# A change to a kernel

A Trainium2 kernel in Tile. Each change is traced through the code before it is run; then its result is given, and at the end why.

## The inputs

From the reference program:

~~~python
D_MODEL = 2048
BATCH = 1
SEQ = 512
DEPTH = 1
N_HEADS_MLA = 8
Q_LORA_RANK = 512
KV_LORA_RANK = 512
QK_NOPE_DIM = 128
QK_ROPE_DIM = 64
QK_HEAD_DIM = QK_NOPE_DIM + QK_ROPE_DIM
V_HEAD_DIM = 128
MLA_WIDTH = N_HEADS_MLA * V_HEAD_DIM
N_HEADS_SB = 8
SB_HEAD_DIM = 128
SB_WIDTH = N_HEADS_SB * SB_HEAD_DIM
D_FF = -(-8 * D_MODEL // (3 * 256)) * 256
D_IN = Q_LORA_RANK + KV_LORA_RANK + QK_ROPE_DIM + 3 * SB_WIDTH + 2 * D_MODEL
Q_BLOCK = 128
ROPE_THETA = 10000.0
EPS = 1e-6
kernel_name = "hybrid_mla_stickbreaking_gated_block"
_drawn_inputs = setup_inputs
def setup_inputs(seed: int = 0) -> dict:
    key = jax.random.key(seed)
    ks = jax.random.split(key, 24)
    f32 = jnp.float32
    def nrm(k, shape, fan_in):
        return jax.random.normal(k, shape, f32) * (fan_in ** -0.5)
    def gain(k, n):
        return 1.0 + 0.02 * jax.random.normal(k, (DEPTH, n), f32)
    x = jax.random.normal(ks[0], (BATCH, SEQ, D_MODEL), f32)
    c = jax.random.normal(ks[1], (BATCH, D_MODEL), f32)
    offset = jax.random.randint(ks[2], (BATCH, 1), 0, 1024, dtype=jnp.int32)
    positions = offset + jnp.arange(SEQ, dtype=jnp.int32)[None, :]
    return {
        "x": x,
        "c": c,
        "positions": positions,
        "w_ada": nrm(ks[3], (DEPTH, D_MODEL, 6 * D_MODEL), D_MODEL),
        "b_ada": 0.02 * jax.random.normal(ks[4], (DEPTH, 6 * D_MODEL), f32),
        "g_norm1": gain(ks[5], D_MODEL),
        "g_norm2": gain(ks[6], D_MODEL),
        "w_in": nrm(ks[7], (DEPTH, D_MODEL, D_IN), D_MODEL),
        "g_q_latent": gain(ks[8], Q_LORA_RANK),
        "g_kv_latent": gain(ks[9], KV_LORA_RANK),
        "w_uq": nrm(ks[10], (DEPTH, Q_LORA_RANK, N_HEADS_MLA * QK_HEAD_DIM), Q_LORA_RANK),
        "w_ukv": nrm(ks[11], (DEPTH, KV_LORA_RANK, N_HEADS_MLA * (QK_NOPE_DIM + V_HEAD_DIM)), KV_LORA_RANK),
        "g_q_head": gain(ks[12], QK_HEAD_DIM),
        "g_k_head": gain(ks[13], QK_HEAD_DIM),
        "w_proj_mla": nrm(ks[14], (DEPTH, MLA_WIDTH, D_MODEL), MLA_WIDTH),
        "w_proj_sb": nrm(ks[15], (DEPTH, SB_WIDTH, D_MODEL), SB_WIDTH),
        "w_out": nrm(ks[16], (DEPTH, D_MODEL, D_MODEL), D_MODEL),
        "w_ffn_in": nrm(ks[17], (DEPTH, D_MODEL, 2 * D_FF), D_MODEL),
        "w_ffn_out": nrm(ks[18], (DEPTH, D_FF, D_MODEL), D_FF),
    }
def setup_inputs(seed=0):
    import zlib
    import numpy as np
    out = dict(_drawn_inputs(seed))
    spreads = {}
    factors = {'g_norm1': 6.739,
     'g_norm2': 4.083,
     'g_q_latent': 8.0,
     'g_kv_latent': 8.0,
     'g_q_head': 8.0,
     'g_k_head': 8.0}
    for name, (base, spread) in spreads.items():
        noise = np.random.default_rng([zlib.crc32(name.encode()), seed]).standard_normal(out[name].shape)
        drawn = base * np.exp(spread * noise) if base else spread * noise
        out[name] = __import__('jax').numpy.asarray(drawn.astype(out[name].dtype))
    for name, factor in factors.items():
        out[name] = (out[name] * factor).astype(out[name].dtype)
    return out
~~~

## The kernel

This version passes the check below. Parts that the changes do not touch are left out, as marked.

~~~python
import math
from contextlib import ExitStack
import numpy as np
import concourse.bass as bass
import concourse.tile as tile
from concourse import mybir
from concourse._compat import with_exitstack
F32 = mybir.dt.float32
F32R = mybir.dt.float32r
BF16 = mybir.dt.bfloat16
I32 = mybir.dt.int32
AF = mybir.ActivationFunctionType
ALU = mybir.AluOpType
P = 128
T = 512
NT = T // P
D = 2048
KD = D // P
LAT = 512
KL = LAT // P
H = 8
DFF = 5632
FT = DFF // P
FG = FT // 4
# ... lines 25 to 61 left out
        self.tc, self.engine, self.on = tc, engine, False
# ... lines 63 to 90 left out
):
    nc = tc.nc
    vec, act, pe = Ordered(tc, nc.vector), Ordered(tc, nc.scalar), Ordered(tc, nc.tensor)
# ... lines 94 to 96 left out
    wp = ctx.enter_context(tc.tile_pool(name="wp", bufs=3))
# ... lines 98 to 101 left out
    dp = ctx.enter_context(tc.tile_pool(name="dp", bufs=1, space=bass.MemoryType.DRAM))
    pp = ctx.enter_context(tc.tile_pool(name="pp", bufs=1, space=bass.MemoryType.PSUM))
    uid = [0]
    def nm(s):
        uid[0] += 1
        return f"{s}_{uid[0]}"
    def t2(name, dtype=F32, w=T):
        return tp.tile([P, w], dtype, tag="t2", name=nm(name))
    gpark = [dp.tile([P, T], F32, name=f"gpark_{g}") for g in range(NE + NF)]
    ypark = [dp.tile([P, T], F32, name=f"ypark_{g}") for g in range(H)]
    xpark = [dp.tile([P, T], F32, name=f"xpark_{g}") for g in range(KD)]
    onesw = ep.tile([P, T], F32, name="onesw")
    nc.gpsimd.memset(onesw, 1.0)
    PSB = {"mm": 3, "s": 2, "t": 2, "y": 1}
    def ps(tag, w=T):
        return pp.tile([P, w], F32, tag=tag, name=nm("ps_" + tag), bufs=PSB[tag])
# ... lines 118 to 123 left out
    ident = consts[:, 0:P]
# ... lines 125 to 138 left out
    vec.tensor_copy(identb, ident)
# ... lines 140 to 146 left out
    def sync_dma(dst, src):
        tc.keep_in_program_order(nc.sync.dma_start(dst, src))
    def load(src, w=2048):
        raw = rp.tile([P, w], F32, tag="raw", name=nm("raw"))
        sync_dma(raw, src)
        return raw
    def split_w(raw, a, b):
        hi = wp.tile([P, b - a], F32R, tag="whi", name=nm("whi"), bufs=3)
        lo = wp.tile([P, b - a], F32R, tag="wlo", name=nm("wlo"), bufs=3)
        act.copy(hi, raw[:, a:b])
        vec.tensor_tensor(lo, raw[:, a:b], hi.bitcast(F32), ALU.subtract)
        return hi, lo
    def split_t(src, name):
        hi = t2(name + "h", F32R)
        lo = t2(name + "l", F32R)
        act.copy(hi, src)
        vec.tensor_tensor(lo, src, hi.bitcast(F32), ALU.subtract)
# ... lines 164 to 173 left out
    def step(fn, src=None, w=0, a=0, b=0):
        steps.append((fn, src, w, a, b))
    chunk_now = [None, None]
    def fetch(s):
        fn, src, w, a, b = s
        if chunk_now[0] is not src:
            chunk_now[0], chunk_now[1] = src, load(src, w)
# ... lines 181 to 198 left out
    cb = ep.tile([P, D], F32, name="cb")
    cps = []
    ctags = ("mm", "mm", "mm", "s")
    for i in range(D // T):
        cr = t2("crow")[0:1, :]
        nc.scalar.dma_start(cr, c_d[:, i * T:(i + 1) * T])
# ... lines 205 to 210 left out
    def ada_tile(name, j, src):
        ada_part(name, j, src)
# ... lines 213 to 216 left out
    def ada_part(name, j, src):
        raw = load(src)
# ... lines 219 to 227 left out
    for k in range(KD):
        t = t2("xt")
        sync_dma(t, xT[k * P:(k + 1) * P, :])
# ... lines 231 to 241 left out
    def diag_cols(r, c0):
# ... lines 243 to 246 left out
        for part in (rh, rl):
            dg = t2("diag", F32R)
            for t in range(NT):
                vec.tensor_scalar(dg[:, t * P:(t + 1) * P], ident, part[:, t:t + 1], None, ALU.mult)
# ... lines 251 to 255 left out
    def colsum(o, sq, first=True, last=True):
        for t in range(NT):
            pe.matmul(o[:, t:t + 1], sq[:, t * P:(t + 1) * P], ones[:, 0:1],
                             start=first and t == 0, stop=last, skip_group_check=True)
    def rstd_row(o, n, between=None):
# ... lines 261 to 263 left out
        if between:
            between()
# ... lines 266 to 268 left out
        act.copy(r, o)
# ... lines 270 to 285 left out
    def norm_tile(src, rstd, gs, sh, name):
        t = t2("nt")
        vec.scalar_tensor_tensor(t, src, gs, rstd, ALU.mult, ALU.mult)
# ... lines 289 to 322 left out
    vec.on = act.on = True
# ... lines 324 to 333 left out
    for i in range(D // T):
        act.copy(cb[:, i * T:(i + 1) * T], cps[i])
# ... lines 336 to 339 left out
    def between():
        vec.scalar_tensor_tensor(ada["gs1"][:, 0:1], ada["gs1"][:, 0:1], 1.0, col(C_G1), ALU.add, ALU.mult)
        ada_part("sh1", 0, w_ada[0])
    st["rstd1"] = rstd_row(o, D, between)
    vec.tensor_tensor(xt[0], xt[0], st["rstd1"], ALU.mult)
    h = []
    def make_h(k, early=False):
# ... lines 347 to 349 left out
        if not early:
# ... lines 351 to 363 left out
    LTAG = ("t", "t", "s", "s", "mm", "mm", "mm", "y")
# ... lines 365 to 373 left out
    def lat_half():
        st["part"] = []
        for m in range(8):
            t = t2("part")
            (act.copy if m % 2 else vec.tensor_copy)(t, st["lat"][m])
# ... lines 379 to 402 left out
    def gate_mm(g, half, w, start, stop):
        if start:
            gate_part[g] = ps("mm")
        dense(gate_part[g], h, 8, 8 * half, KD, w, start=start, stop=stop)
    def gate_save_half(g):
        t = t2("gpart")
        act.copy(t, gate_part[g])
# ... lines 410 to 441 left out
        vec.on = act.on = False
# ... lines 443 to 459 left out
    def kpe_mm(half, w):
        if half == 0:
            st["kpe"] = ps("mm")
# ... lines 463 to 492 left out
    def kpe_done():
        kr_raw, kpe_sq = rope(st.pop("kpe"), col(C_GKR))
        for j in range(2):
# ... lines 496 to 498 left out
            act.copy(hi[v], kr_raw[v])
            vec.tensor_tensor(x[v], kr_raw[v], hi[v].bitcast(F32), ALU.subtract)
            act.copy(x[z], kr_raw[z])
# ... lines 502 to 507 left out
    def transposes(src, n, pt, i, pr):
        o = ps("t")
        for c in range(n):
            pe.transpose(o[:, c * P:(c + 1) * P], src[:, c * P:(c + 1) * P], ident)
        off = (i - 2 * pr) * P
        ov = o[:, 0:n * P].rearrange("p (c q) -> p c q", q=P)
        for j0 in range(0, n, 2):
# ... lines 515 to 518 left out
            act.copy(hv, ov[:, j0:j1])
# ... lines 520 to 534 left out
    def evac_v(banks):
        out = []
        for b in banks:
            hi, lo = t2("vh", F32R), t2("vl", F32R)
            act.copy(hi, b)
# ... lines 540 to 543 left out
    def gap(n=1):
        for _ in range(n):
# ... lines 546 to 584 left out
    def att_av(hd, pr):
# ... lines 586 to 589 left out
        if pr == 1:
            if hd.key[0] == "a":
                y = t2("y")
                act.copy(y, hd.y)
                nc.scalar.dma_start(ypark[hd.key[1]], y)
            else:
                y_sb[hd.key[1]] = split_t(hd.y, "yb")
            hd.y = None
    def mla_q(hd, w):
        p = ps("mm")
# ... lines 600 to 609 left out
    def mla_k(hd, w):
        p = ps("mm")
# ... lines 612 to 615 left out
    def mla_v(w, b):
        bank = ps("mm")
        for t in (2 * b, 2 * b + 1):
            for kk in range(KL):
                mm3(bank[:, (t % 2) * 256:(t % 2 + 1) * 256], sl(st["ckv"][kk], t * P, (t + 1) * P),
                    sl(w, kk * 256, (kk + 1) * 256), kk == 0, kk == KL - 1)
        return evac_v([bank])[0]
    def mla_rope_q(w):
        p = ps("mm")
        dense(p, st["cq"], KL, 0, KL, w)
        st["rps"] = p
    def mla_rope_fin():
        raw, sq = rope(st.pop("rps"), col(C_GQR))
        qr = []
        for j in range(2):
            q = t2("qr", F32R)
            v, z = halves[j], halves[1 - j]
            act.copy(q[v], raw[v])
# ... lines 634 to 637 left out
    def mla_chunk(w):
        src = w_mla[:, moff[0]:moff[0] + w]
        moff[0] += w
        return src
    src = mla_chunk(512)
    step(mla_rope_q, src, 512, 0, 512)
# ... lines 644 to 646 left out
    def gate_fill(n):
        for _ in range(n):
# ... lines 649 to 651 left out
            if st.get("fhalf", 0) == 0:
# ... lines 653 to 661 left out
    for hh in range(H):
        hd = Head()
        hd.key, hd.j = ("a", hh), hh % 2
# ... lines 665 to 667 left out
        last = hh == H - 1
# ... lines 669 to 671 left out
        else:
            sw = 1024 if last else 1536
        src = mla_chunk(sw)
# ... lines 675 to 679 left out
        step(qk, src, sw, 0, 1024)
# ... lines 681 to 684 left out
        if hd.j == 0:
# ... lines 686 to 688 left out
            step(v_part, src, sw, 1024, 2048)
        elif not last:
            step(mla_rope_q, src, sw, 1024, 1536)
# ... lines 692 to 702 left out
        else:
            gate_fill(1)
            if not last:
# ... lines 706 to 709 left out
    if st.get("fhalf", 0):
# ... lines 711 to 746 left out
    def sb_qk(hd, nme, half, w):
        if half == 0:
            st["sbp"] = ps("mm")
# ... lines 750 to 753 left out
    def sb_v(hd, c, w):
        if c == 0:
            st["vb"] = [ps("mm"), ps("mm")]
        for t in range(NT):
            for kk in range(4):
                k = 4 * c + kk
                mm3(st["vb"][t // 2][:, (t % 2) * 256:(t % 2 + 1) * 256], sl(h[k], t * P, (t + 1) * P),
                    sl(w, kk * 256, (kk + 1) * 256),
# ... lines 762 to 766 left out
    for hp in range(H // 2):
        vt = []
        for j in range(2):
            hd = Head()
            hd.key = ("b", 2 * hp + j)
# ... lines 772 to 791 left out
    def gate_get(g):
        if g in parked and g not in sgt:
            s = t2("sg")
            sync_dma(s, parked[g])
            sgt[g] = s
    y_mla = []
    def y_back(i):
        if i < H:
            y = t2("yl")
            sync_dma(y, ypark[i])
# ... lines 802 to 804 left out
    def merge(b, m, w):
# ... lines 806 to 810 left out
        p = ps("mm")
# ... lines 812 to 834 left out
    def out_half(m, half, w):
        if half == 0:
            st["xr"] = t2("xr")
            sync_dma(st["xr"], xT[m * P:(m + 1) * P, :])
            st["op"] = ps("mm")
# ... lines 840 to 875 left out
    def last_sum(th):
# ... lines 877 to 882 left out
        r = rsqrt_cols(ms, D, 2)
        st["dgh"] = t2("diag")
        for t in range(2):
            vec.tensor_scalar(st["dgh"][:, t * P:(t + 1) * P], ident, r[:, t:t + 1], None, ALU.mult)
    def last_row(th):
        o = ps("y")
        pe.matmul(o[:, 0:256], ones, st.pop("dgh")[:, 0:256], start=True, stop=True)
        act.copy(st["rstd2"][:, half_cols(th)], o[:, 0:256])
# ... lines 891 to 897 left out
        gs, sh = ada["gs2"][:, k:k + 1], ada["sh2"][:, k:k + 1]
        t = x1[k][:, c]
        vec.scalar_tensor_tensor(t, t, gs, st["rstd2"][:, c], ALU.mult, ALU.mult)
        name = ((1, 1), (1, 2), (2, 1), (2, 2))[2 * th + k // 8]
        if name != (2, 1):
            x = t2("x", F32R)
            act.activation(x[:, 0:256], t, AF.Identity, bias=sh)
            vec.scalar_tensor_tensor(x[:, 256:512], t, sh, x[:, 0:256].bitcast(F32), ALU.add, ALU.subtract)
            X[name, k % 8] = x[:, 0:256], x[:, 256:512], x
        act.activation(t, t, AF.Identity, bias=sh)
    def sums(a, b, put):
        lo, hi = slice(0, 256), slice(256, 512)
        s12, s34 = t2("s12"), t2("s34")
        vec.tensor_tensor(s12[:, lo], b[:, hi], a[:, hi], ALU.subtract)
        vec.scalar_tensor_tensor(s12[:, hi], s12[:, lo], -1.0, a[:, lo], ALU.mult, ALU.subtract)
        put(1, split_t(s12, "x12"))
        vec.tensor_tensor(s34[:, lo], a[:, lo], a[:, hi], ALU.subtract)
        vec.scalar_tensor_tensor(s34[:, hi], b[:, lo], -1.0, s12[:, hi], ALU.mult, ALU.subtract)
        put(3, split_t(s34, "x34"))
    def x_sums(j):
        def put(i, pair):
            h_, l_ = pair
            X[i, j] = h_[:, 0:256], l_[:, 0:256]
            X[i + 1, j] = h_[:, 256:512], l_[:, 256:512]
        sums(x1[j], x1[j + 8], put)
        x1[j] = x1[j + 8] = None
    def last_a(w):
        xr = t2("xr")
        sync_dma(xr, xT[LM * P:(LM + 1) * P, :])
        x1.append(xr)
        st["lw"] = [w]
        st["lp"] = [ps("mm"), ps("mm")]
        st["rstd2"] = t2("rstd")
        last_mm(0, range(0, 8))
    def last_b(w):
        st["lw"].append(w)
        ep_cm.__exit__(None, None, None)
        rp_cm.__exit__(None, None, None)
        st["rp2"] = ctx.enter_context(tc.tile_pool(name="rp2", bufs=10, reuse_waits="tile"))
        ffn_begin()
        vec.on = act.on = pe.on = True
        last_mm(0, range(8, 16))
        last_evac(0)
        last_mm(1, range(0, 5))
        last_sum(0)
        last_mm(1, range(5, 10))
        last_row(0)
        last_mm(1, range(10, 16))
        last_evac(1)
        vec.on = act.on = False
        st["lw"] = None
    step(last_a, w_out_f[LM], 2048, 0, 1024)
    step(last_b, w_out_f[LM], 2048, 1024, 2048)
    raws = {}
    BLOCK = {"11": (0, 0), "21": (1, 0), "12": (0, 1), "22": (1, 1),
             "T3": (0, 1)}
    def raw_src(key):
        stage, g, blk, j = key
        kh, col_ = BLOCK[blk]
        if stage == "b":
            q, g = g
            return (w_ff2[g * 4 + 2 * q + col_].rearrange("p (m h x) -> p m h x", m=4, h=2)[:, :, kh], False)
        kp = kh * 4 + j
        if g == 0:
            return w_ff0[kp].rearrange("p (x u c) -> p x u c", u=2, c=P)[:, :, col_], True
        src = w_ff1[(g - 1) * 8 + col_:g * 8:2, :, kp * 256:(kp + 1) * 256]
        return src.rearrange("m p x -> p m x"), False
    def raw_load(key):
        if key in raws:
            return
        r = st["rp2"].tile([P, 1024], F32, tag="raw2", name=nm("raw2"))
        src, km = raw_src(key)
        sync_dma(r.rearrange("p (a b) -> p a b", b=128 if km else 256), src)
        raws[key] = r
    def raw_add(key, onto):
        src, km = raw_src(key)
        nc.gpsimd.dma_start(raws[onto].rearrange("p (a b) -> p a b", b=128 if km else 256), src,
                            accum_op=ALU.add)
    def kmc(key, ap):
        if key[0] == "a" and key[1] == 0:
# ... lines 978 to 1015 stand in the diff
    made = {}
    cur = {"load": 0, "add": 0, "make": 0}
    pieces = []
    def add_piece(args, use):
        pieces.append(args)
        ev.append((len(pieces) - 1, use))
    def add_do(fn):
        ev.append((None, fn))
# ... lines 1024 to 1031 stand in the diff
                    piece_add(*pieces[cur["add"]])
                    cur["add"] += 1
                made[cur["make"]] = piece_make(*pieces[cur["make"]])
                cur["make"] += 1
    def run_ev():
        for i, fn in ev:
            if i is None:
                fn()
            else:
                ahead_to(i, 2, 6)
                fn(made.pop(i))
    def ffn_begin():
        ahead_to(0, 0, 3)
    def prod_mm(bank, hl, w, kk, first, last):
        wh, wl = w
        cs = slice(kk * 512, kk * 512 + 512)
        xh, xl = hl[:2]
        for t in range(2):
            mm3(bank[t], (xh[:, t * P:(t + 1) * P], xl[:, t * P:(t + 1) * P]), (wh[:, cs], wl[:, cs]),
                first, last, skip_group_check=True)
    def tb(*tags):
        return [ps(t) for t in tags]
    def ffn_in_early(g, i):
        G = groups.setdefault(g, {})
        prod = ("E1", "E2")[i]
        for j in range(KD // 4):
            def use(w, j=j):
                if i == j == 0:
                    G["A"] = tb(*(("s", "s"), ("t", "t"))[g % 2])
                for kk in range(2):
                    prod_mm(G["A"], X[PROD[prod][0], 2 * j + kk], w, kk, i == 0 and j == 0 and kk == 0,
                            i == 1 and j == KD // 4 - 1 and kk == 1)
            add_piece(("a", g, prod, j), use)
        def out():
            for t in range(2):
                x = t2(("p1", "s1")[i])
                act.activation(x, G["A"][t], (AF.Copy, AF.Silu)[i])
                if g > 0:
                    nc.gpsimd.dma_start(epark[g, i, t], x)
                else:
                    G[("p1", "s1")[i], t] = x
        add_do(out)
    def ffn_in_group(g, early):
        G = groups.setdefault(g, {})
        n = KD // 4
        def fetch_early(name):
            for t in range(2):
                G[name, t] = t2(name)
                sync_dma(G[name, t], epark[g, ("p1", "s1").index(name), t])
        def product(prod, bank, start, stop):
            def use(w, j):
                if j == 0 and start:
                    G[bank] = tb(*{"A": ("s", "s"), "B": ("t", "t"), "C": ("mm", "mm"), "D": ("mm", "y")}[bank])
                for kk in range(2):
                    prod_mm(G[bank], X[PROD[prod][0], 2 * j + kk], w, kk, start and j == 0 and kk == 0,
                            stop and j == n - 1 and kk == 1)
            for j in range(n):
                add_piece(("a", g, prod, j), lambda w, j=j: use(w, j))
        def both(fn):
            add_do(lambda: [fn(t) for t in range(2)])
        def before_d(t):
            if t == 0:
                G["D"] = tb("mm", "y")
            act.copy(G["D"][t], G["p1", t] if early else G["A"][t])
            if early:
                del G["p1", t]
        def after_p5(t):
            G["z", t] = t2("z")
            act.copy(G["z", t], G["B"][t])
        def after_p6(t):
            if t == 0:
                G["C"] = tb("mm", "mm")
            act.copy(G["C"][t], G["D"][t])
            G["u", t] = t2("u")
            act.copy(G["u", t], G["D"][t])
        def after_p3(t):
            u = G["u", t]
            vec.tensor_tensor(u, u, G["B"][t], ALU.add)
        def after_p7(t):
            z = G["z", t]
            vec.tensor_tensor(z, z, G["C"][t], ALU.add)
        def after_p2(t):
            if early:
                s = G.pop(("s1", t))
            else:
                s = t2("silu")
                act.activation(s, G["A"][t], AF.Silu)
            vec.tensor_tensor(s, s, G.pop(("u", t)), ALU.mult)
            G["a1", t] = s
        def after_p4(t):
            s = t2("silu2")
# ... lines 1123 to 1150 stand in the diff
             for g in range(1, NPRE) for i in range(2) for t in range(2)}
    apark = [dp.tile([P, 7 * T], F32, name=f"apark_{i}") for i in range(2 * FG)]
    yraw = {}
    def pk(i, a, n, part):
        return apark[i].rearrange("p (a h x) -> p a h x", h=2, x=256)[:, a:a + n, part]
    def park(i, a, pair):
        for part, t in enumerate(pair):
            nc.gpsimd.dma_start(pk(i, a, 2, part), t.bitcast(F32).rearrange("p (a x) -> p a x", a=2))
    def back(src, j, o):
        for b in range(2):
            for t in range(2):
                c = j + 2 * b
                pe.matmul(o[:, b * 256 + t * P:b * 256 + (t + 1) * P], src[t][:, c * P:(c + 1) * P], ident,
                          start=b == t == 0, stop=b == t == 1, is_transpose=True, skip_group_check=True)
    def act_back1(g):
        src = [groups[g].pop(("a1", t)) for t in range(2)]
        for j in range(2):
            o = ps(("mm", "y")[j])
            back(src, j, o)
            y = t2("y1")
            act.copy(y, o)
            park(2 * g + j, 0, split_t(y, "y1"))
            yraw[g, j] = y
    def act_back2(g):
        src = [groups[g].pop(("a2", t)) for t in range(2)]
        lo, hi = slice(0, 256), slice(256, 512)
        ss = []
        for j in range(2):
            o = ps(("mm", "y")[j])
            back(src, j, o)
            y2 = t2("y2")
            act.copy(y2, o)
            y1 = yraw.pop((g, j))
            x = t2("x22", F32R)
            act.copy(x[:, 0:256], y2[:, 256:512])
            s12, s34 = t2("s12"), t2("s34")
            vec.tensor_tensor(s12[:, lo], y2[:, hi], y2[:, lo], ALU.subtract)
            vec.scalar_tensor_tensor(s12[:, hi], s12[:, lo], -1.0, y1[:, lo], ALU.mult, ALU.subtract)
            vec.tensor_tensor(s34[:, lo], y1[:, lo], y2[:, lo], ALU.subtract)
            vec.scalar_tensor_tensor(s34[:, hi], y1[:, hi], -1.0, s12[:, hi], ALU.mult, ALU.subtract)
            vec.tensor_tensor(x[:, 256:512], y2[:, 256:512], x[:, 0:256].bitcast(F32), ALU.subtract)
            nc.gpsimd.dma_start(apark[2 * g + j].rearrange("p (a x) -> p a x", x=T)[:, 2], x.bitcast(F32))
            ss.append((s12, s34))
# ... lines 1194 to 1199 stand in the diff
    add_do(first_norms)
    def mark_banks():
        for o in tb("mm", "mm", "mm", "y"):
            pe.matmul(o, onesr, X[(1, 1), 0][2], start=True, stop=True)
    for g in range(0, NPRE, 2):
        for i in range(2):
            ffn_in_early(g, i)
            ffn_in_early(g + 1, i)
    for g in range(FG):
        ffn_in_group(g, g < NPRE)
    def at_product(n, fn):
        i = next(i for i, e in enumerate(ev) if e[0] == n)
        ev.insert(i, (None, fn))
    def second_norms(k):
        norm2(k, 1)
        norm2(k + 8, 1)
        x_sums(k)
    at_product(4, mark_banks)
    at_product(1, lambda: last_sum(1))
    at_product(2, lambda: last_row(1))
# ... lines 1220 to 1286 stand in the diff
                    add_do(lambda i=i: out_tile(q, 0, i, (1,), ("s", "t", "s", "t")[i]))
            if prod == "P1" and ci == q == 0:
# ... lines 1289 to 1311 stand in the diff
            m = 4 * (2 * q + col_) + i
            xres[m] = t2("xo")
            sync_dma(xres[m], xpark[m])
    def out_tile(q, col_, i, rows, tag):
        m = 4 * (2 * q + col_) + i
        o = ps(tag)
# ... lines 1318 to 1324 stand in the diff
        (nc.gpsimd if q == 0 or rows[-1] == 0 else nc.sync).dma_start(outT[m * P:(m + 1) * P, cs], xr[:, cs])
    for ci in range(len(CH)):
        for q in range(2):
            ffn_out_chunk(ci, q)
    run_steps()
    run_ev()
def _km(w):
    k, m = w.shape
    return w.reshape(k // P, P, m // P, P)
def _mmajor(w):
    t = _km(w)
    return np.ascontiguousarray(t.transpose(2, 1, 0, 3)).reshape(w.shape[1] // P, P, -1)
def _pack(inputs):
    a = {k: np.asarray(v) for k, v in inputs.items()}
    f = {}
    f["xT"] = np.ascontiguousarray(a["x"][0].T)
    f["pos"] = np.ascontiguousarray(a["positions"].reshape(1, T))
    colsT = lambda v: v.reshape(-1, P).T
    gq, gk = a["g_q_head"][0], a["g_k_head"][0]
    dup = lambda v: np.concatenate([v, v])[:, None]
    f["cols"] = np.ascontiguousarray(np.concatenate([
        colsT(a["b_ada"][0]), colsT(a["g_norm1"][0]), colsT(a["g_norm2"][0]),
        colsT(a["g_q_latent"][0]), colsT(a["g_kv_latent"][0]),
        gq[:128, None], gk[:128, None], dup(gq[128:]), dup(gk[128:])], axis=1))
    f["consts"] = _consts()
    f["c"] = np.ascontiguousarray(a["c"].reshape(1, D))
    f["w_ada"] = np.ascontiguousarray(a["w_ada"][0].T).reshape(6 * KD, P, D)
    wi = a["w_in"][0]
    lat = _km(wi[:, :8 * P]).reshape(8, 2, P, 8, P)
    f["w_lat"] = np.ascontiguousarray(lat.transpose(0, 2, 1, 3, 4)).reshape(8, P, 2048)
    kpe = wi[:, 1024:1088]
    f["w_kpe"] = _mmajor(np.concatenate([kpe, kpe], axis=1))[0]
    uq = a["w_uq"][0].reshape(LAT, H, 192)
    ukv = a["w_ukv"][0].reshape(LAT, H, 256)
    lin = lambda w: _km(w).transpose(1, 0, 2, 3).reshape(P, -1)
    ropew = [lin(np.concatenate([uq[:, i, 128:], uq[:, i + 1, 128:]], axis=1)) for i in range(0, H, 2)]
    parts = [ropew[0]]
    for hp in range(H // 2):
        h0, h1 = 2 * hp, 2 * hp + 1
        parts += [lin(uq[:, h0, :128]), lin(ukv[:, h0, :128]),
                  lin(np.concatenate([ukv[:, h0, 128:], ukv[:, h1, 128:]], axis=1)),
                  lin(uq[:, h1, :128]), lin(ukv[:, h1, :128])]
        if hp < H // 2 - 1:
            parts.append(ropew[hp + 1])
    f["w_mla"] = np.ascontiguousarray(np.concatenate(parts, axis=1))
    sq, sk, sv = (wi[:, 1088 + i * 1024:1088 + (i + 1) * 1024] for i in range(3))
    sqm, skm = _mmajor(sq), _mmajor(sk)
    parts = []
    for hp in range(H // 2):
        v = lin(sv[:, hp * 256:(hp + 1) * 256])
        parts += [sqm[2 * hp], skm[2 * hp], v[:, :2048], v[:, 2048:], sqm[2 * hp + 1], skm[2 * hp + 1]]
    f["w_sb"] = np.stack(parts)
    f["w_gate"] = _mmajor(wi[:, 4160:])
    pair = lambda w: np.ascontiguousarray(
        _mmajor(w).reshape(8, 2, P, 1024).transpose(0, 2, 1, 3)).reshape(8, P, 2048)
    f["w_pa"] = pair(a["w_proj_mla"][0])
    f["w_pb"] = pair(a["w_proj_sb"][0])
    f["w_out"] = _mmajor(a["w_out"][0])
    fi = _km(a["w_ffn_in"][0])
    idx = np.arange(FT).reshape(FG, 4)
    order = np.stack([idx, idx + FT], axis=2).reshape(FG, 8)
    f0 = fi[:, :, order[0]].reshape(8, 2, P, 8, P)
    f["w_ff0"] = np.ascontiguousarray(f0.transpose(0, 2, 1, 3, 4)).reshape(8, P, 2048)
    f1 = fi[:, :, order[1:].reshape(-1)]
    f["w_ff1"] = np.ascontiguousarray(f1.transpose(2, 1, 0, 3)).reshape(80, P, 2048)
    fo = _km(a["w_ffn_out"][0]).reshape(FG, 4, P, 4, 4, P)
    f["w_ff2"] = np.ascontiguousarray(fo.transpose(0, 3, 2, 4, 1, 5)).reshape(FG * 4, P, 2048)
    return f
_INS = ["xT", "pos", "cols", "consts", "c", "w_ada", "w_lat", "w_kpe", "w_mla", "w_sb",
        "w_gate", "w_pa", "w_pb", "w_out", "w_ff0", "w_ff1", "w_ff2"]
def kernel(**inputs):
    import concourse.bacc as _bacc
    from concourse.bass_utils import run_bass_kernel_spmd as _run
    packed = _pack(inputs)
    nc = _bacc.Bacc("TRN2", target_bir_lowering=False, num_devices=1)
    arrays, args = {}, []
    for name in _INS:
        a = np.ascontiguousarray(packed[name])
        arrays[f"in_{name}_dram"] = a
        args.append(nc.dram_tensor(f"in_{name}_dram", a.shape, mybir.dt.from_np(a.dtype),
                                   kind="ExternalInput").ap())
    args.append(nc.dram_tensor("out_0_dram", (D, T), F32, kind="ExternalOutput").ap())
# ... lines 1407 to 1409 left out
    return np.ascontiguousarray(r.results[0]["out_0_dram"].T)[None]
~~~

## The check

Each version is built for the chip and then run in the instruction-level simulator with its race detector on. The run must end, and the outputs must be finite and agree with the reference within bounds. A version can fail by a data race, a semaphore race, a deadlock, NaN or inf, wrong values, a read of memory that it has not written, or a refusal by the build. The simulator fills memory that was never written with NaN and refuses most reads of bytes that still belong to an earlier tile. Tile gives a tile its slot at its first write; tiles of one tag take their slots in the order in which the code first writes them, while other ready work may be reordered; a deadlock over slots is found when the kernel is built.

## Change 1, to the kernel above

~~~diff
--- before.py
+++ after.py
@@ -978,38 +978,37 @@
             return ap.rearrange("p (k m c) -> p k m c", k=2, m=4)
         return ap.rearrange("p (m k c) -> p k m c", k=2, m=4)
     PROD = {
-        "P1": ((1, 1), "11", None), "P5": (1, "12", "11"), "P7": (3, "T3", None), "P3": (4, "22", None),
-        "P6": (2, "22", "11"), "P2": ((1, 2), "21", None), "P4": ((2, 2), "21", "22"),
-        "E1": ((1, 1), "11", None), "E2": ((1, 2), "21", None),
+        "P1": ((1, 1), (), "11", ("11",), ()),
+        "P5": (1, (("11", "12", "11"),), "11", ("11", "12"), ("12",)),
+        "P6": (2, (("11", "22", "11"),), "11", ("11", "22"), ()),
+        "P3": (4, (), "22", ("22",), ("22",)),
+        "P7": (3, (), "T3", ("T3",), ("T3",)),
+        "P2": ((1, 2), (), "21", ("21",), ()),
+        "P4": ((2, 2), (("21", "21", "11"),), "21", ("21", "11"), ("11", "21")),
+        "E1": ((1, 1), (), "11", ("11",), ("11",)),
+        "E2": ((1, 2), (), "21", ("21",), ("21",)),
+        "E6": (2, (("11", "12", "11"), ("12", "22", "11")), "12", ("11", "12", "22"), ("22",)),
+        "E5": (1, (), "11", ("11",), ("11",)),
+        "E4": ((2, 2), (("21", "21", "12"),), "21", ("21", "12"), ("12", "21")),
+        "K5": (1, (("11", "12", "11"),), "11", ("11", "12"), ()),
+        "K3": (4, (), "22", ("22",), ()),
+        "K7": (3, (("12", "12", "22"),), "12", ("12", "22"), ("12", "22")),
     }
-    INTO = {"a": {"P5": "11", "P6": "11", "P4": "21"}, "b": {"P5": "11", "P6": "22", "P4": "21"}}
-    LAST = {"a": {"P5": ("12",), "P7": ("T3",), "P3": ("22",), "P4": ("11", "21"), "E1": ("11",), "E2": ("21",)},
-            "b": {"P5": ("12",), "P7": ("T3",), "P6": ("11",), "P4": ("21", "22")}}
-    T2_AT = {"a": "11", "b": "22"}
-    def piece_keys(stage, g, prod, j):
-        _, x, y = PROD[prod]
-        if prod == "P4":
-            y = T2_AT[stage]
-        return [(stage, g, b, j) for b in (y, x) if b]
     def piece_add(stage, g, prod, j):
         if prod == "P7":
             raw_add((stage, g, "22", j), (stage, g, "T3", j))
     def piece_make(stage, g, prod, j):
-        _, x, y = PROD[prod]
-        key = (stage, g, x, j)
-        if prod == "P4":
-            y = T2_AT[stage]
-        if y:
-            kd = (stage, g, INTO[stage][prod], j)
-            vec.tensor_tensor(raws[kd], raws[key], raws[stage, g, y, j], ALU.add)
-            key = kd
-        r = raws[key]
+        _, sums_, blk, _, last = PROD[prod]
+        rw = lambda b: raws[stage, g, b, j]
+        for d, x, y in sums_:
+            vec.tensor_tensor(rw(d), rw(x), rw(y), ALU.add)
+        key, r = (stage, g, blk, j), rw(blk)
         hi = wp.tile([P, 1024], F32R, tag="whi", name=nm("whi"), bufs=3)
         lo = wp.tile([P, 1024], F32R, tag="wlo", name=nm("wlo"), bufs=3)
         v4 = lambda t: t.rearrange("p (k m c) -> p k m c", k=2, m=4)
         act.copy(v4(hi), kmc(key, r))
         vec.tensor_tensor(v4(lo), kmc(key, r), v4(hi).bitcast(F32), ALU.subtract)
-        for b in LAST[stage].get(prod, ()):
+        for b in last:
             del raws[stage, g, b, j]
         return hi, lo
     ev = []
@@ -1024,8 +1023,9 @@
     def ahead_to(i, n_make, n_load):
         while cur["load"] < min(i + n_load + 1, len(pieces)) or cur["make"] < min(i + n_make + 1, len(pieces)):
             if cur["load"] <= cur["make"] or cur["load"] < min(i + n_load + 1, len(pieces)):
-                for key in piece_keys(*pieces[cur["load"]]):
-                    raw_load(key)
+                stage, g, prod, j = pieces[cur["load"]]
+                for b in PROD[prod][3]:
+                    raw_load((stage, g, b, j))
                 cur["load"] += 1
             else:
                 while cur["add"] < min(cur["make"] + 4, cur["load"]):
@@ -1123,28 +1123,43 @@
             act.activation(s, G["C"][t], AF.Silu)
             vec.tensor_tensor(s, s, G.pop(("z", t)), ALU.mult)
             G["a2", t] = s
-        if not early:
+        if early:
+            if g > 0:
+                add_do(lambda: fetch_early("p1"))
+            both(before_d)
+            product("E6", "D", False, True)
+            both(after_p6)
+            if g > 0:
+                add_do(lambda: act_back2(g - 1))
+            product("E5", "B", True, False)
+            both(after_p5)
+            product("P7", "C", False, False)
+            both(after_p7)
+            product("P3", "B", False, True)
+            both(after_p3)
+            if g > 0:
+                add_do(lambda: fetch_early("s1"))
+            both(after_p2)
+            product("E4", "C", False, True)
+            both(after_p4)
+        else:
             product("P1", "A", True, False)
-        elif g > 0:
-            add_do(lambda: fetch_early("p1"))
-        if g > 0:
             add_do(lambda: act_back2(g - 1))
-        both(before_d)
-        product("P5", "B", True, False)
-        both(after_p5)
-        product("P6", "D", False, True)
-        both(after_p6)
-        product("P3", "B", False, True)
-        both(after_p3)
-        product("P7", "C", False, False)
-        both(after_p7)
-        if not early:
+            both(before_d)
+            product("P5", "B", True, False)
+            both(after_p5)
+            product("P6", "D", False, True)
+            both(after_p6)
+            product("P3", "B", False, True)
+            both(after_p3)
+            product("P7", "C", False, False)
+            both(after_p7)
+            if g == FG - 1:
+                add_do(lambda: (y_load(0, "P1"), y_load(0, "P5")))
             product("P2", "A", False, True)
-        elif g > 0:
-            add_do(lambda: fetch_early("s1"))
-        both(after_p2)
-        product("P4", "C", False, True)
-        both(after_p4)
+            both(after_p2)
+            product("P4", "C", False, True)
+            both(after_p4)
         add_do(lambda: act_back1(g))
     groups = {}
     epark = {(g, i, t): dp.tile([P, T], F32, name=f"epark_{g}_{i}_{t}")
@@ -1194,6 +1209,21 @@
         for j, (s12, s34) in enumerate(ss):
             park(2 * g + j, 3, split_t(s12, "y12"))
             park(2 * g + j, 5, split_t(s34, "y34"))
+    CH = ((0, 1), (2, 3, 4), (5, 6), (7, 8), (9, 10))
+    NAMES = {"P1": (1, 1), "P5": 1, "P7": 3, "P3": 4, "P6": 2, "P2": (1, 2), "P4": (2, 2)}
+    SLOT = {(1, 1): 0, (1, 2): 1, (2, 2): 2, 1: 3, 2: 4, 3: 5, 4: 6}
+    ORDER = ("P1", "P5", "P6", "P3", "P7", "P2", "P4")
+    BANK = {"P1": "A", "P2": "A", "P5": "B", "P3": "B", "P7": "C", "P4": "C", "P6": "D"}
+    TAGS = {"A": ("s", "s"), "B": ("t", "t"), "C": ("mm", "mm"), "D": ("mm", "y")}
+    Y = {}
+    acc = {}
+    def y_load(ci, prod):
+        c = SLOT[NAMES[prod]]
+        for g in CH[ci]:
+            for j in range(2):
+                t = t2("yb", F32R)
+                sync_dma(t.bitcast(F32), apark[2 * g + j][:, c * T:(c + 1) * T])
+                Y[g, j, prod] = t
     def first_norms():
         for k in range(8):
             norm2(k, 0)
@@ -1220,67 +1250,69 @@
     for k in range(8):
         at_product(3 + k // 2, lambda k=k: norm2(k + 8, 0))
         at_product(7 + 3 * k, lambda k=k: second_norms(k))
-    CH = ((0, 1, 2), (3, 4), (5, 6), (7, 8), (9, 10))
-    NAMES = {"P1": (1, 1), "P5": 1, "P7": 3, "P3": 4, "P6": 2, "P2": (1, 2), "P4": (2, 2)}
-    SLOT = {(1, 1): 0, (1, 2): 1, (2, 2): 2, 1: 3, 2: 4, 3: 5, 4: 6}
-    ORDER = ("P1", "P5", "P7", "P3", "P6", "P2", "P4")
-    BANK = {"P1": "A", "P2": "A", "P5": "B", "P3": "B", "P7": "C", "P4": "C", "P6": "D"}
-    TAGS = {"A": ("s", "s"), "B": ("t", "t"), "C": ("mm", "mm"), "D": ("mm", "y")}
-    Y = {}
-    acc = {}
-    fin = {}
-    def y_load(ci, prod):
-        c = SLOT[NAMES[prod]]
-        for g in CH[ci]:
-            for j in range(2):
-                t = t2("yb", F32R)
-                sync_dma(t.bitcast(F32), apark[2 * g + j][:, c * T:(c + 1) * T])
-                Y[g, j, prod] = t
     def ffn_out_chunk(ci, q):
         B = {}
         gs = CH[ci]
         final = ci == len(CH) - 1
-        def evac(prod):
+        def gather(name, b):
             for t in range(2):
-                bank = B[BANK[prod]][t]
-                if ci == 0:
-                    a = t2("acc")
-                    act.copy(a, bank)
-                    acc[q, prod, t] = a
+                if (q, name, t) in acc:
+                    a = acc[q, name, t]
+                    vec.tensor_tensor(a, a, B[b][t], ALU.add)
                 else:
-                    a = acc[q, prod, t]
-                    vec.tensor_tensor(a, a, bank, ALU.add)
-                if final:
-                    finish(q, prod, t)
+                    a = acc[q, name, t] = t2("acc")
+                    act.copy(a, B[b][t])
+        def seed(b, src):
+            B[b] = tb(*TAGS[b])
+            for t in range(2):
+                act.copy(B[b][t], B[src][t])
+        def after(prod):
+            if prod == "P1":
+                seed("D", "A")
+            if prod == "P5":
+                gather("22", "B")
+            if prod == "P6":
+                seed("C", "D")
+                gather("12", "D")
+            if prod == "P3":
+                gather("12", "B")
+            if prod == "P7":
+                gather("22", "C")
+            if prod == "P2":
+                gather("11", "A")
+            if prod == "P4":
+                gather("21", "C")
+        def between(prod, n):
+            if prod == "P2" and n >= 2:
+                out_tile(q, 1, n - 2, (0, 1), "t")
+            if prod == "P4" and n < 2:
+                out_tile(q, 1, 2 + n, (0, 1), "t")
+            if prod == "P4" and n >= 2:
+                for i in (2 * n - 4, 2 * n - 3):
+                    out_tile(q, 0, i, (0,), "t")
         for prod in ORDER:
-            start = prod in ("P1", "P5", "P7", "P6")
-            if ci == 0 and q == 0:
+            start = prod in ("P1", "P5")
+            if ci == 0 and q == 0 and prod not in ("P1", "P5"):
                 add_do(lambda prod=prod: y_load(0, prod))
+            name = prod if ci else {"P5": "K5", "P3": "K3", "P7": "K7"}.get(prod, prod)
             for gi, g in enumerate(gs):
                 def use(w, prod=prod, gi=gi, g=g, start=start):
                     b = BANK[prod]
                     if gi == 0 and start:
                         B[b] = tb(*TAGS[b])
                     for kk in range(2):
-                        if final and prod == "P2" and gi + kk > 0:
-                            out_tile(q, 1, 2 * gi + kk - 1, (0, 1), ("y", "t", "t")[2 * gi + kk - 1])
-                        if final and prod == "P4":
-                            if gi == kk == 0:
-                                out_tile(q, 1, 3, (0, 1), "y")
-                            else:
-                                out_tile(q, 0, 2 * gi + kk - 1, (0,), ("t", "t", "y")[2 * gi + kk - 1])
-                                if gi == kk == 1:
-                                    out_tile(q, 0, 3, (0,), "t")
+                        if final:
+                            between(prod, 2 * gi + kk)
                         y = Y[g, kk, prod]
                         prod_mm(B[b], (y[:, 0:256], y[:, 256:512]), w, kk, start and gi == 0 and kk == 0,
                                 gi == len(gs) - 1 and kk == 1)
                         if q == 1:
                             del Y[g, kk, prod]
-                add_piece(("b", (q, g), prod, 0), use)
-            add_do(lambda prod=prod: evac(prod))
+                add_piece(("b", (q, g), name, 0), use)
+            add_do(lambda prod=prod: after(prod))
             if final and prod == "P5":
                 add_do(lambda: out_load(q, 1))
-            if final and prod == "P6":
+            if final and prod == "P3":
                 add_do(lambda: out_load(q, 0))
             if final and prod == "P4":
                 for i in range(4):
@@ -1289,23 +1321,6 @@
                 add_do(lambda: act_back2(FG - 1))
             if q == 1 and ci + 1 < len(CH):
                 add_do(lambda prod=prod: y_load(ci + 1, prod))
-    def finish(q, prod, t):
-        get = lambda n: acc[q, n, t]
-        if prod == "P6":
-            u = get("P6")
-            vec.tensor_tensor(u, u, get("P1"), ALU.add)
-            z = get("P5")
-            vec.tensor_tensor(z, z, get("P7"), ALU.add)
-            vec.tensor_tensor(z, z, u, ALU.add)
-            c12 = get("P3")
-            vec.tensor_tensor(c12, c12, u, ALU.add)
-            fin[q, 2, 2, t], fin[q, 1, 2, t] = z, c12
-            c = get("P4")
-            vec.tensor_tensor(c, c, u, ALU.add)
-        if prod == "P2":
-            fin[q, 1, 1, t] = get("P2")
-        if prod == "P4":
-            fin[q, 2, 1, t] = get("P4")
     xres = {}
     def out_load(q, col_):
         for i in range(4):
@@ -1318,7 +1333,7 @@
         for r in rows:
             for t in range(2):
                 pe.transpose(o[:, (2 * r + t) * P:(2 * r + t + 1) * P],
-                             fin[q, r + 1, col_ + 1, t][:, i * P:(i + 1) * P], ident)
+                             acc[q, f"{r + 1}{col_ + 1}", t][:, i * P:(i + 1) * P], ident)
         xr = xres[m]
         cs = slice(256 * rows[0], 256 * rows[-1] + 256)
         vec.scalar_tensor_tensor(xr[:, cs], o[:, cs], (ngt2 if col_ == 0 else ada["gt2"])[:, m:m + 1], xr[:, cs], ALU.mult, ALU.add)
~~~

### Trace

1. The hunks, in order.
   - `PROD` gains block sums, keys to load and keys to drop. `INTO`, `LAST`, `T2_AT` and `piece_keys` go, and `piece_make` runs the listed sums on `raw2` tiles (pool `rp2`, 10 slots).
   - `ahead_to` loads the keys in `PROD[prod][3]`.
   - `ffn_in_group` is split: early groups run E6, E5, P7, P3, E4, and late groups keep the old order. The last group preloads Y for P1 and P5.
   - `CH`, `ORDER`, `BANK`, `TAGS` and `y_load` move up. `CH[0]` is now (0, 1), and `ORDER` puts P6 and P3 before P7.
   - `ffn_out_chunk` replaces `evac` by `gather`, `seed` and `after`. Banks D and C are seeded by `act.copy`, and only P1 and P5 start a bank. `between` issues `out_tile` on tag `t`.
   - `finish` goes, and `out_tile` reads `acc[q, "rc", t]`.

2. Do the early weight sums still give the old operands? E6 does 11 = 12+11, then 12 = 22+11, so block 12 holds 11+12+22. The old P6 held the same sum in 11. E5 then reads 11 = 11+12, the old P5 operand. E4 does 21 = 21+12, the old P4 sum with 11+12+22. P7 takes a fresh T3 with 22 added by `raw_add`. The operands agree.

3. Can an early reload meet a stale key? P3 needs a new 22, and E6 drops 22 at its make. E6 j=0 is piece n and P3 j=0 is n+12. `ahead_to(i, 2, 6)` loads n+12 at i = n+6, and makes through n+7 were issued by then. The old entry is gone, so the reload happens.

4. Do 10 `raw2` slots suffice? E6 j=0 loads three tiles and releases 22. Before j=3, 11 and 12 are held for three j's, 6 tiles, and j=3 brings 9. After E6, 8 remain, and each E5 make needs no new load and drops one. P7, P3 and E4 bring one at a time. In stage b with `CH[0]` = (0, 1), 11, 12 and 22 for two groups make 6. No make needs an eleventh tile to release the first ten.

5. Stage b sums and outputs. For chunk 0, K5 makes 11+12, P6 makes 11+12+22, K3 reads 22 and K7 makes 12+22, which is T3. P4 adds 21 to the kept 11.
   - A ends as P1+P2, gathered as "11".
   - "22" takes B after P5, then C = P1+P6+P7.
   - "12" takes D = P1+P6, then B = P5+P3.
   - "21" takes C with P4 added.
   The removed `finish` formed P5+P7+u, P3+u and P4+u with u = P6+P1, the old P3 bank holding P5+P3 and the old P4 bank P7+P4. The algebra matches, and all four `acc` names have writers before `out_tile` reads them.

6. Are the `has_written` bits set where a seeded bank is accumulated? The Trainium skill's PSUM page says a ScalarE write leaves the bits alone and a matmul without `first_mm` adds only where the bit is set. C and D use `mm` and `y`. `mark_banks` writes all 512 columns of those four banks. Later uses in the printed lines are 512-wide products, or `back`, which starts once and then covers all four 128-column parts with fp32 transposes. The new `between` uses only `t`, and the closing out tiles use `s` and `t`, which P1 and P5 restart. The seeds find set bits.

7. Who holds the single `y` bank in the first output chunk? `PSB = {"mm": 3, "s": 2, "t": 2, "y": 1}`. For ci = q = 0 the events appended are:
   - P1 products for groups 0 and 1;
   - `after("P1")`, which does `seed("D", "A")`: `tb("mm", "y")` and two `act.copy` writes, so D[1] takes the only `y` slot;
   - the unchanged lines `if prod == "P1" and ci == q == 0:` and `add_do(lambda: act_back2(FG - 1))`;
   - P5 products and `after("P5")`;
   - `y_load(0, "P6")`, P6 products and `after("P6")`.
   D[1] is read last by `seed("C", "D")` and `gather("12", "D")` in `after("P6")`. The slot cannot be released before P6's products.

8. What does `act_back2(10)` need meanwhile? For j=0, `ps("mm")` has slots left: D took one of three. For j=1, `ps(("mm", "y")[1])` asks for `y`, whose first write is the transpose in `back`. It must wait for D[1]'s release, hence for P6. In the replaced code D was not opened until P6 began, after this call, so the bank was free here.

9. Could the scheduler simply put the j=1 half after P6? `pe.on`, `act.on` and `vec.on` were set False in `last_b`, so engine order alone may not forbid it. The t2 tag must be tested. In j=1, `y2 = t2("y2")` is first written by `act.copy(y2, o)` with o the blocked `y` bank. Every t2 tile whose first write comes later in the code waits behind that write.

10. Which t2 tiles follow it? `y_load(0, "P6")` makes `t = t2("yb", F32R)` for g = 0, 1 and j = 0, 1, and `sync_dma` is their first write. Only P1 and P5 are preloaded, by the line in the last late group, and the guard `prod not in ("P1", "P5")` leaves P6's load after `act_back2`. P6 reads `Y[g, kk, "P6"]`, exactly those tiles.
    The circle is: j=1 transposes wait for `y`; `y` waits for `after("P6")`; that waits for P6 products; they wait for the P6 `yb` loads; those wait in tag order for `y2`, which waits for the j=1 transposes.

11. Does any line break it? `after("P5")` also writes t2 tiles (`acc`), which stall behind `y2` too. No other `y` slot exists, and D[1] has no earlier release. More free t2 slots would not help, since the first-write order is what binds. In the early branch the same call sits after `both(after_p6)`, and in the late branch before `both(before_d)`, so D is closed at both of those places. This place alone has D open.

12. Weighing. Weight sums, raw slots, accumulate bits and output algebra hold in the printed lines. The circle over the `y` bank and tag t2 depends on no timing, because each edge is a data dependence, a one-slot tag or the fixed first-write order. It is met while slots are assigned, before any value is computed. The forecast is a deadlock found at build, at `act_back2(FG - 1)` after `seed("D", "A")`.

Verdict before the run: it deadlocks (chance of passing: 4 in 100).

### Result

The version deadlocked.

~~~text
DeadlockException: Deadlock detected!
Tile ps_y_3313_18065 (needed by I-18066, InstMatmult from kernel.py::66) is waiting for a slot of tag 'y' of pool 'pp' (bufs=1); all of that tag's slots are held by ps_y_3307_18045.
Tile whi_3330_18126 (needed by I-18128, InstTensorCopy from kernel.py::66) is waiting for a slot of tag 'whi' of pool 'wp' (bufs=3); all of that tag's slots are held by whi_3300_18009, whi_3304_18028, whi_3326_18107.
If the tiles on a line above must be live at the same time, raise bufs= for their tag or give some of them another tag.
  line 1422, in kernel: with tile.TileContext(nc) as tc:
~~~

## Trying a fix

Steps 7 to 10 found it: `ps_y_3307_18045` is D[1] from `seed("D", "A")`, and `ps_y_3313_18065` is the bank of `act_back2(FG - 1)` at j=1. `y` has bufs=1. The waiting `whi_3330_18126` is a consequence. The repair tried here runs `act_back2` before that seed.

~~~diff
--- before.py
+++ after.py
@@ -1310,4 +1310,6 @@
                             del Y[g, kk, prod]
                 add_piece(("b", (q, g), name, 0), use)
+            if prod == "P1" and ci == q == 0:
+                add_do(lambda: act_back2(FG - 1))
             add_do(lambda prod=prod: after(prod))
             if final and prod == "P5":
@@ -1318,6 +1320,4 @@
                 for i in range(4):
                     add_do(lambda i=i: out_tile(q, 0, i, (1,), ("s", "t", "s", "t")[i]))
-            if prod == "P1" and ci == q == 0:
-                add_do(lambda: act_back2(FG - 1))
             if q == 1 and ci + 1 < len(CH):
                 add_do(lambda prod=prod: y_load(ci + 1, prod))
~~~

With the call ahead of `after("P1")`, only bank A on `s` is open, so `mm` and `y` serve both halves and are then free for D. The four transposes of `back` leave all 512 columns marked for the seed. No new tile or piece is added. The risk is a fault hidden behind the build stop: likely the `t2` total with eight preloaded `yb` tiles, or a wrong value in the reordered sums, though the printed algebra holds. Chance of passing: 84 in 100.

The patched version passed the check.

The pass confirms that running `act_back2` before the seed removes the clash over `y`; the patched version was not run on a chip. The patch cures the fault and gives up only that call's place behind the D seed. The try's "Steps 7 to 10 found it" is too wide: step 9 says `pe.on` was set False, but the printed line is `vec.on = act.on = False`. No other printed place needs mending.

## Why change 1 failed

Once `ps_y_3307` is taken by D[1], the P5 products have not released `whi_3300` and `whi_3304`, which by the count of `nm` calls are the P5 pieces of groups 0 and 1. The other two `whi` names are the P6 pieces.

The likely edge is PE order. `last_b` sets `pe.on = True` and then only `vec.on = act.on = False`, so the P5 products stay behind the blocked transpose. P6 stands behind P5, and the last reads of D[1] stand behind P6. The body of `Ordered` is not printed, so this edge stays likely.

The deciding rule comes from the code and the message: a one-slot tag cannot serve a tile needed before its holder's last read. In the kernel before the change, D was opened only when P6 started, after this call.

On a chip. The build stops while the instructions are being ordered, so no program exists and nothing reaches a chip.

The trace in hindsight. The forecast was right. Steps 7 and 8 decided it.

Step 9 is false: "`pe.on`, `act.on` and `vec.on` were set False in `last_b`". In the printed lines `pe.on` stays True.

Step 10's circle through the P6 `yb` loads and t2 follows from the first-write order, but the message does not show it. The message names no t2 tile, and the P5 weights are still held, so the stop already lies at P5.

The patched version keeps the sums, raw slots and seeded banks of steps 2 to 6 and passes, which settles those doubts for the check.

To carry over. When a change makes an accumulator bank live earlier or longer, list every helper called within its new span that asks for the same PSUM tag, and compare with that tag's `bufs`. Check which engines are still held in program order from the exact flag assignments.
